# A change to a kernel

A Trainium2 kernel in raw Bass. Each change is traced through the code before it is run; then its result is given, and at the end why.

## The inputs

From the reference program:

~~~python
D_MODEL = 1024
BATCH = 1
SEQ = 256
DEPTH = 2
HEAD_DIM = 64
N_HEADS_A = 8
N_HEADS_B = 8
N_KV_B = 2
GQA_GROUP = N_HEADS_B // N_KV_B
DILATED_BRANCHES = ((128, 1), (512, 4), (2048, 16))
SWA_WINDOW = 128
BLK = 128
ROPE_THETA = 10000.0
D_FF = 3584
N_EXPERTS = 8
TOP_K = 2
RMS_EPS = 1e-5
WIDTH_A = N_HEADS_A * HEAD_DIM
WIDTH_B = N_HEADS_B * HEAD_DIM
KV_WIDTH_B = N_KV_B * HEAD_DIM
MIX_WIDTH = WIDTH_A + WIDTH_B
IN_SIZES = (WIDTH_A, WIDTH_A, WIDTH_A, WIDTH_B, KV_WIDTH_B, KV_WIDTH_B)
IN_WIDTH = sum(IN_SIZES)
IN_SPLITS = tuple(int(c) for c in np.cumsum(IN_SIZES)[:-1])
N_DENSE = (DEPTH + 1) // 2
N_MOE = DEPTH // 2
DEPTH_2 = 1
CTX_LEN = 256
GRID_W = 64
N_HEADS = 8
D_ATTN = N_HEADS * 2 * HEAD_DIM
D_HYENA = D_MODEL
SHORT_CONV = 3
FILTER_EMB = 33
FILTER_ORDER = 64
DECAY_TARGET = 1e-2
FAST_DECAY_PCT = 0.3
SLOW_DECAY_PCT = 1.5
D_FF_2 = 2816
Q_BLOCK = 128
N_MOD = 9
N_PROJ = 3 * D_HYENA + 3 * D_ATTN + 2 * D_MODEL
EPS = 1e-6
_drawn_inputs = setup_inputs
def setup_inputs(seed=0):
    out = dict(first_inputs(seed))
    for name, value in second_inputs(seed + 1).items():
        if name != "x":
            out[name + "_2"] = value
    return out
def setup_inputs(seed=0):
    import zlib
    import numpy as np
    out = dict(_drawn_inputs(seed))
    spreads = {}
    factors = {'mix_norm_a': 3.757,
     'mix_norm_b': 3.913,
     'sinks': 4.783,
     'ffn_norm': 3.191,
     'final_norm': 2.795,
     'b_ada_2': 3.733,
     'norm_g_2': 4.8,
     'hy_conv_b_2': 36.881,
     'filt_b1_2': 4.479,
     'filt_b2_2': 4.377,
     'filt_b3_2': 3.135,
     'filt_freq_2': 8.0,
     'lambda_k1_2': 24.632,
     'subln_g_2': 64.0,
     'lambda_q2_2': 3.835,
     'lambda_k2_2': 6.613}
    for name, (base, spread) in spreads.items():
        noise = np.random.default_rng([zlib.crc32(name.encode()), seed]).standard_normal(out[name].shape)
        drawn = base * np.exp(spread * noise) if base else spread * noise
        out[name] = jnp.asarray(drawn.astype(out[name].dtype))
    for name, factor in factors.items():
        out[name] = (out[name] * factor).astype(out[name].dtype)
    return out
~~~

## The kernel

This version passes the check below. Parts that the changes do not touch are left out, as marked.

~~~python
import math
from contextlib import ExitStack
import numpy as np
import concourse.bass as bass
from concourse import mybir
F32 = mybir.dt.float32
F32R = mybir.dt.float32r
I32 = mybir.dt.int32
U32 = mybir.dt.uint32
ALU = mybir.AluOpType
ACT = mybir.ActivationFunctionType
X = mybir.AxisListType.X
P = 128
SEQ = 256
D = 1024
KC = D // P
TILES = SEQ // P
HD = 64
THETA = 10000.0
FF = 3584
FF2 = 2816
NE = 8
QKV = 2304
BW = 512
FB = 256
NB1 = FF // FB
# ... lines 27 to 59 left out
    first = {k: v for k, v in parts.items()}
    parts = {}
    half = HD // 2
# ... lines 63 to 71 left out
    tt = t[:, None]
# ... lines 73 to 109 left out
def build(nc, t, out, AT1, N1, AT2, N2):
    ctx = ExitStack()
    with ctx:
        def sb(name, shape, dt=F32):
            return ctx.enter_context(nc.sbuf_tensor(name, shape, dt))
# ... lines 115 to 118 left out
        with nc.sbuf_tensor("hTR", [P, KC, SEQ], F32R) as hTR:
            pass
        hT = sb("hT", [P, KC, SEQ])
        with nc.sbuf_tensor("hcTR", [P, KC, SEQ], F32R) as hcTR:
            pass
        hcT = sb("hcT", [P, KC, SEQ])
        with nc.sbuf_tensor("xnR", [P, TILES, D], F32R) as xnR:
            pass
        xn = sb("xn", [P, TILES, D])
        with nc.sbuf_tensor("ringL", [P, 2, KC, BW], F32R) as ringL:
            pass
        ringA = sb("ringA", [P, 2, KC, BW])
        with nc.sbuf_tensor("ringH", [P, 2, KC // 2, BW], F32R) as ringH:
# ... lines 132 to 137 left out
        vcol = sb("vcol", [P, 3, P])
        modT = sb("modT", [P, 6, KC, 2])
        adaS = sb("adaS", [P, 3, 2, KC])
        cT = sb("cT", [P, KC, 32])
# ... lines 142 to 149 stand in the diff
        posi = sb("posi", [P, TILES], I32)
        posf = sb("posf", [P, TILES])
        cosT = sb("cosT", [P, TILES, HD])
        sinT = sb("sinT", [P, TILES, HD])
        small = sb("small", [P, 512])
# ... lines 155 to 161 left out
        with nc.sbuf_tensor("arena", [P, AR_N], F32) as arena:
            pass
        with nc.sbuf_tensor("arenaR", [P, AR_N], F32R) as arenaR:
            pass
        with nc.sbuf_tensor("xs", [P, 2, KC, SEQ], F32R) as xs:
# ... lines 167 to 169 left out
        xgs = sb("xgs", [P, 2, KC, P], F32R)
        As = sb("As", [P, 2, 2, KC // 2, BW], F32R)
        Bs = sb("Bs", [P, FB // P, 2, D], F32R)
        hds = sb("hds", [P, 2, 2, FB // P, P], F32R)
# ... lines 174 to 197 left out
        by_rows = lambda v: v.rearrange("p k n -> p (k n)").rearrange("p (q n) -> p q n", q=FB // P)
        def down_home(p, b):
            return by_rows(xs[:, 0, :, :] if p["name"] == "ff0x" else hTR[:, :, :]), by_rows(ringH[:, b % 2, :, :])
        xgT = ar(0, KC, P)
        ye = arenaR[:, 1024:1024 + D], hTR[:, 0:4, :].rearrange("p k n -> p (k n)")
        sel = ar(2048, TILES, P)
        selg = ar(2304, TILES, P)
        selT = arenaR[:, 2560:2560 + TILES * P].rearrange("p (t s) -> p t s", t=TILES)
# ... lines 206 to 212 stand in the diff
        hs, hd, ha = ar(H0, TILES, D), ar(H0 + 2048, TILES, D), ar(H0 + 4096, TILES, D)
        flt = ar(H0 + 6144, 1024)
# ... lines 215 to 228 left out
        O2 = qraw
# ... lines 230 to 235 stand in the diff
        Kc, Vc = gateG[:, 0:2, :], cs
# ... lines 237 to 247 left out
        ps = ctx.enter_context(nc.psum_tensor("ps", [P, 8, 512], F32))
# ... lines 249 to 254 left out
        ident = k1("ident")
# ... lines 256 to 259 left out
        A_full = [[sem(f"A_full{s}{h}") for h in range(2)] for s in range(2)]
        B_full = [sem(f"B_full{s}") for s in range(2)]
        A_lo_free = sem("A_lo_free")
        tile_done = sem("tile_done")
# ... lines 264 to 271 left out
        silu_done, h_ready, tp_done, hdT_ready, down_done, acc_free = (sem(n) for n in ("silu_done", "h_ready", "tp_done", "hdT_ready", "down_done", "acc_free"))
        A_high, A_split = sem("A_high"), sem("A_split")
        B_high, B_low = sem("B_high"), sem("B_low")
        hd_high = sem("hd_high")
        xs_high, xs_split, xr_high, xr_split, xg_high, xg_split = (sem(n) for n in ("xs_high", "xs_split", "xr_high", "xr_split", "xg_high", "xg_split"))
# ... lines 277 to 282 left out
        cleared, placed, put, rows_back = (sem(n) for n in ("cleared", "placed", "put", "rows_back"))
        gathered, xg_ready, selg_tp, selgT_ready, mixed_back, added = (sem(n) for n in ("gathered", "xg_ready", "selg_tp", "selgT_ready", "mixed_back", "added"))
# ... lines 285 to 297 left out
        ph = {}
# ... lines 299 to 308 left out
        def proj(name, nb, tiles=2, by="both", split=False):
# ... lines 310 to 315 left out
        def ffn(name, nb, times=1, loads=2):
# ... lines 317 to 330 left out
        ADA = {}
# ... lines 332 to 381 left out
        def pairs(eng, nb, first=0, straight=False):
# ... lines 383 to 395 left out
        def blocks(eng, nb, body, head=1):
            m = (nb - 1) // 2
            for i in range(head):
                body(i, 0, False)
                body(i, 1, False)
            with eng.Fori(head, m) as i:
                body(i, 0, False)
# ... lines 403 to 408 stand in the diff
            return e * (8 * p["nb"]) + i * 16 + A_LANDED[p["a"] + u]
        def ffn_count(p, T, e, i, u, tt, back=0):
            return e * (2 * p["nb"]) + i * 4 + (2 * u + (tt + 1) * (2 // T) - 2 * back + p["s"])
        def thru(p, T, e, i, u, tt, back=0):
            return ffn_count(p, T, e, i, u, tt, back) + (p["td"] - p["s"])
        def started(v):
            return not isinstance(v, int) or v > 0
# ... lines 416 to 431 left out
        def _(sp):
# ... lines 433 to 453 left out
            def load_ffn(p, wg, wu, wd, e=0, ring=None, also=None):
                nb = p["nb"]
                vd = wd.rearrange("(k p) n -> p k n", p=P)
                def A(n, i, u):
                    a0 = p["a"] + u
                    for h in range(2):
                        if isinstance(i, int) and i == 0 and a0 - 2 not in SPLIT:
                            half_free(a0, h)
                        else:
                            sp.wait_ge(A_split, e * (2 * nb) + i * 4 + (2 * (p["q"] + u) - 3 + h))
                        sl = slice(4 * h, 4 * h + 4)
                        sp.dma_start(ringA[:, a0 % 2, sl, 0:FB], w2d(wg)[:, sl, bass.ds(n * FB, FB)]).then_inc(A_full[a0 % 2][h], 16)
                        sp.dma_start(ringA[:, a0 % 2, sl, FB:BW], w2d(wu)[:, sl, bass.ds(n * FB, FB)]).then_inc(A_full[a0 % 2][h], 16)
                def B(n, i, u):
                    b0 = p["b"] + u
                    v = e * nb + i * 2 + (b0 - 1)
                    if started(v):
                        sp.wait_ge(B_low, v)
                    sp.dma_start(ringB[:, b0 % 2, :, :], vd[:, bass.ds(n * 2, 2), :]).then_inc(B_full[b0 % 2], 16)
# ... lines 473 to 489 left out
                if nb % 2:
                    A(nb - 1, m, 0)
                    B(nb - 2, m - 1, 1)
                    B(nb - 1, m, 0)
                else:
# ... lines 495 to 542 stand in the diff
            at = 0
# ... lines 544 to 613 left out
        def _(pe):
# ... lines 615 to 641 left out
                nb, T = p["nb"], p["tiles"]
# ... lines 643 to 666 left out
                nb, T = p["nb"], p["tiles"]
# ... lines 668 to 685 left out
            def feed(p, lhs, T, e=0, ready=None, xsm=None, after=None, head=1, leads=True, drains=True, rows=None, turns_free=None, halves=False):
# ... lines 687 to 758 left out
                def body(i, u, last):
                    lead = leads and isinstance(i, int) and i == 0 and u == 0
                    prev = (i, 0) if u else (i - 1, 1)
                    if lead and rows:
                        gu_rows()
                        return
                    gu(i, u, 0)
                    if turns_free and isinstance(i, int):
                        turns_free(2 * i + u)
                    if not lead:
                        turn(*prev)
                    gu(i, u, 1)
                    if last and drains:
                        down(*prev, tts=(0,))
                        turn(i, u)
                        down(*prev, tts=(1,))
                        (down_halves if halves else down)(i, u, weights=down_home(p, p["b"] + u))
                    elif not lead:
                        down(*prev)
                    if after and isinstance(i, int):
# ... lines 779 to 838 stand in the diff
                    for k in range(4):
# ... lines 840 to 852 left out
            def scatter(e, tt):
                if tt == 0:
                    pe.wait_ge(acc_free, e + (moe["f"] + 1))
                    if not isinstance(e, int) or e < NE - 1:
                        pe.wait_ge(xg_ready, 2 * e + 4)
                final = isinstance(e, int) and e == NE - 1
                if final != bool(tt):
                    pe.wait_ge(added, 2 * e + tt)
                bank = 2 if final and tt else 6
                for half in range(2):
                    for q in range(2):
                        last = mm(ps[:, bank + half, :], selT[:, tt, :], ye[q][:, half * 512:(half + 1) * 512], start=q == 0, stop=q == 1)
                last.then_inc(mixed_back, 1)
# ... lines 866 to 899 stand in the diff
                if m in COL_OF:
# ... lines 901 to 910 left out
            def modulation(n, bank=1):
# ... lines 912 to 915 left out
                a0 = ADA[n][0]
# ... lines 917 to 1053 left out
            before, c0 = k1("before"), 2 * NE
# ... lines 1055 to 1063 left out
            with pe.If(pe.value_load(most[0:1, 0:1], min_val=0, max_val=SEQ) < CAP + 1):
# ... lines 1065 to 1068 left out
                expert(NE - 1)
                idle_products(2)
# ... lines 1071 to 1077 stand in the diff
                if n in (1, 2):
                    for hf in range(2):
                        turn_rows("ff0x", n - 1, hf)
            def x_rows_out(n):
                if n == 1:
                    pe.wait_ge(x_ready, XR["moe"])
# ... lines 1084 to 1088 left out
            def context_tile(q):
                p, tt = ph["kvc"], q % 2
                a0 = p["a"] + q // 2
# ... lines 1092 to 1365 left out
        def _(act):
# ... lines 1367 to 1424 left out
                nb, T = p["nb"], p["tiles"]
# ... lines 1426 to 1437 left out
                    act.wait_ge(tile_done, e * (2 * p["nb"]) + i * 4 + TILES_THROUGH[p["a"] + u - 1])
# ... lines 1439 to 1499 left out
            def modulation(n, bank=1):
                act.wait_ge(tile_done, ADA[n][1])
                if n >= 2:
                    act.wait_ge(spread, units_before(n - 1))
                A(arow[:, n % 2, :], ps[:, bank, :], ACT.Copy).then_inc(row_copied, 1)
            def unit_high(e, i, u, h):
                p = ph["moe"]
                act.wait_ge(A_full[(p["a"] + u) % 2][h], unit_landed(p, e, i, u))
                if h == 0:
                    act.wait_ge(A_lo_free, e * NB1 + i * 2 + (p["a"] + u))
# ... lines 1510 to 1531 stand in the diff
                act.wait_ge(B_full[b0 % 2], e * (8 * NB1) + i * 16 + 16 * (b0 // 2 + 1))
                v = ffn_count(p, 2, e, i, u, 1, back)
                if back and started(v):
# ... lines 1535 to 1552 stand in the diff
                A(split_c[0][:, 4 * h:4 * h + 4, :], hcT[:, 4 * h:4 * h + 4, :], ACT.Copy).then_inc(xs_high, 1)
            def rows_part(e, h):
                act.wait_ge(xg_ready, 2 * e + (h + 1))
                A(xgs[:, 0, 4 * h:4 * h + 4, :], xgT[:, 4 * h:4 * h + 4, :], ACT.Copy).then_inc(xg_high, 1)
            def keep_y(e):
                act.wait_ge(down_done, e * (2 * NB1) + (ph["moe"]["s"] + 2 * NB1))
                act.wait_ge(selgT_ready, e + 1)
                A(ye[0], ps[:, 4:6, :].rearrange("p a b -> p (a b)"), ACT.Copy, scale=small[:, 354:355]).then_inc(y_high, 1)
            def expert(e):
                first, final = isinstance(e, int) and e == 0, isinstance(e, int) and e == NE - 1
                def before(n):
                    if n == 0 and final:
# ... lines 1565 to 1600 stand in the diff
            def rope_tables():
                act.wait_ge(vt_copied, 1)
                A(cT[:, :, 0:2].rearrange("p k w -> p w k"), vcol[:, 0, 96:112].rearrange("p (w k) -> p w k", w=2), ACT.Silu).then_inc(c_silu, 1)
# ... lines 1604 to 1742 left out
            with act.If(act.value_load(most[0:1, 0:1], min_val=0, max_val=SEQ) < CAP + 1):
# ... lines 1744 to 1746 left out
                with act.Fori(1, NE - 1) as e:
                    expert(e)
                expert(NE - 1)
# ... lines 1750 to 1756 stand in the diff
                for h in range(2):
                    context_high(h)
            def acc_squares(nm, *turned):
                act.wait_ge(*turned)
                act.wait_ge(down_done, ph[nm]["s"] + 2 * NB2)
                squares(lambda tt: ps[:, 4 + 2 * tt:6 + 2 * tt, :].rearrange("p a b -> p (a b)"), 1, 1e-6)
            def x_rows(n):
                if n == 1:
                    act.wait_ge(x_ready, XR["moe"])
# ... lines 1766 to 1969 left out
        def _(dve):
# ... lines 1971 to 2027 left out
                nb, T = p["nb"], p["tiles"]
# ... lines 2029 to 2050 left out
            def feed(p, T, e=0, ahead=False, head=1, leads=True, drains=True, after=None, within=None, split_rows=None, settles=True):
# ... lines 2052 to 2058 left out
                def body(i, u, last):
# ... lines 2060 to 2072 left out
                    for tt in range(T):
                        buf = tt if T == 2 else u
# ... lines 2075 to 2085 left out
                    else:
                        dve.wait_ge(B_high, e * nb + i * 2 + (p["b"] + u + 1))
                        V.tensor_tensor(Bs[:, :, 1, :], ringB[:, (p["b"] + u) % 2, :, :], f32(Bs[:, :, 0, :]), ALU.subtract).then_inc(B_low, 1)
                    if after and isinstance(i, int):
                        after(2 * i + u)
                blocks(dve, nb, body, head)
                if drains and settles:
# ... lines 2093 to 2114 stand in the diff
                hi, lo = (Bs[:, :, 0, :], Bs[:, :, 1, :]) if dst is None else dst
                V.tensor_tensor(lo, ringB[:, (p["b"] + u) % 2, :, :], f32(hi), ALU.subtract).then_inc(B_low, 1)
            def acc(tt):
                return ps[:, 4 + 2 * tt:6 + 2 * tt, :].rearrange("p a b -> p (a b)")
            def one_hot(e, n, gated):
                flat = lambda v: v[:, bass.ds(e, 1), :].rearrange("p o t -> p (o t)")
# ... lines 2121 to 2153 left out
            def rows_part(e, h):
                dve.wait_ge(xg_high, 2 * e + (h + 1))
                V.tensor_tensor(xgs[:, 1, 4 * h:4 * h + 4, :], xgT[:, 4 * h:4 * h + 4, :], f32(xgs[:, 0, 4 * h:4 * h + 4, :]), ALU.subtract).then_inc(xg_split, 1)
            def expert(e):
                first, final = isinstance(e, int) and e == 0, isinstance(e, int) and e == NE - 1
# ... lines 2159 to 2210 stand in the diff
                dve.wait_ge(xs_high, 2 * ph["ff0c"]["xc"] + h + 1)
# ... lines 2212 to 2219 stand in the diff
            def post(name, src, g, stream, signal):
                dve.wait_ge(nrm_std, SQ[name])
# ... lines 2222 to 2453 left out
            with dve.If(dve.value_load(most[0:1, 0:1], min_val=0, max_val=SEQ) < CAP + 1):
# ... lines 2455 to 2465 left out
                    add(NE - 1, tt)
# ... lines 2467 to 2486 stand in the diff
                    dve.wait_ge(gcol_ready, e + 1)
# ... lines 2488 to 2497 stand in the diff
                for h in range(2):
                    context_low(h)
            dve.sem_inc(x_ready, 1)
            def x_rows(n):
                if n == 0:
                    dve.wait_ge(nrm_std, SQ["final"])
# ... lines 2504 to 2801 left out
~~~

## The check

Each version is built for the chip and then run in the instruction-level simulator with its race detector on. The run must end, and the outputs must be finite and agree with the reference within bounds. A version can fail by a data race, a semaphore race, a deadlock, NaN or inf, wrong values, a read of memory that it has not written, or a refusal by the build. The simulator fills memory that was never written with NaN and refuses most reads of bytes that still belong to an earlier tile. The race detector takes semaphore waits and drains, with what follows from them, as order. Queue order serves between TensorE's matmuls and transposes, except in the row-tile case below; on another engine it does not order a compute instruction's write after an earlier compute instruction's read, whatever the distance. It also counts as data races, when nothing orders them, two engines on one PSUM bank and 32-partition quadrant, reads included; two matmuls from different row tiles of one tiling mode into one bank and quadrant; and two Pool instructions in which different Q7 cores both read or both write the same 16 partitions, the cores being counted from each operand's start partition. A wait on an engine's compute instruction covers its earlier compute instructions. Most reads of SBUF or PSUM bytes last written under another tensor's name are refused, padding included.

## Change 1, to the kernel above

~~~diff
--- before.py
+++ after.py
@@ -142,8 +142,8 @@
         arow = sb("arow", [P, 2, BW])
         sinkr = sb("sinkr", [P, 2, 8])
         rout = sb("rout", [P, KC, NE])
-        sg = sb("sg", [P, 2, FB])
-        hh = sb("hh", [P, 2, FB])
+        sgh = sb("sgh", [P, 2, 2, FB])
+        sg, hh = sgh[:, 0, :, :], sgh[:, 1, :, :]
         ss = sb("ss", [P, 4])
         std = sb("std", [P, 4])
         rr = sb("rr", [P, 4])
@@ -206,7 +206,8 @@
         chosen = ar(2816, TILES, NE)
         xrow = xn[:, 0, :]
         blank = ar(18192, 256)
-        sgW, hhW = (hT[:, k:k + 4, :].rearrange("p k n -> p (k n)").rearrange("p (t n) -> p t n", t=TILES) for k in (0, 4))
+        hidden = sgh[:, :, :, :].rearrange("p a u n -> p (a u n)")
+        hiddenW = hT[:, :, :].rearrange("p k n -> p (k n)").rearrange("p (t n) -> p t n", t=TILES)
         KF = ar(0, 5, D)
         c2 = ar(5120, N2)
         H0 = 5120 + N2
@@ -230,6 +231,8 @@
         SGh, SGd = xn[:, :, :], ar(4096, TILES, D)
         split_u = [arenaR[:, o:o + 2048].rearrange("p (k n) -> p k n", k=KC) for o in (2048, 4096)]
         split_h = [hcTR, hTR]
+        four = lambda v: v.rearrange("p k n -> p (k n)").rearrange("p (u l q c) -> p u l q c", u=2, l=2, q=2)
+        PAIRS = [[hds, four(hTR[:, 4:8, :])], [four(hTR[:, 0:4, :]), four(hcTR[:, 0:4, :])]]
         split_c = [xnR[:, :, :].rearrange("p t n -> p (t n)").rearrange("p (k n) -> p k n", k=KC), hcTR]
         split_x = [xs[:, 1, :, :], hTR]
         x_tok = ar(0, TILES, D)
@@ -403,6 +406,25 @@
                 body(i, 1, False)
             for n in range(2 * m, nb):
                 body(m, n % 2, n == nb - 1)
+        WIDE = 12
+        def past(n):
+            return n // 2, n % 2
+        def pair_home(g, tt=0):
+            return PAIRS[tt][g % 2 if g >= 0 else -1 - g]
+        def pair_count(e, g):
+            return e * (2 * NB1) + (4 * g + 4 + ph["moe"]["s"])
+        def gate_ends(n):
+            return n == WIDE or n < WIDE and n % 4 == 1
+        def up_ends(n):
+            return n == WIDE + 1 or n < WIDE and n % 4 == 3
+        def turned_at(n):
+            return {0: -1, 4: 0, 5: 1, 8: 2, 9: 3, 12: 4, 13: 5}.get(n)
+        def late_home(n):
+            if n == 2:
+                return by_rows(xgs[:, :, :, :].rearrange("p l k n -> p (l k) n")), by_rows(ringH[:, ph["moe"]["b"] % 2, :, :])
+            return by_rows(As[:, n, 0, :, :]), by_rows(As[:, n, 1, :, :])
+        def home_before(g):
+            return -1 if g <= 0 else -2 if g == 1 else 4 if g == 6 else g - 2
         def unit_landed(p, e, i, u):
             if isinstance(e, int) and isinstance(i, int):
                 return A_LANDED[p["a"] + e * p["nb"] + 2 * i + u]
@@ -495,48 +517,46 @@
                     B(nb - 1, m - 1, 1)
             def load_experts(p, wg, wu, wd):
                 nb = p["nb"]
-                def A(e, i, u):
+                def A(e, n):
+                    i, u = past(n)
                     a0 = p["a"] + u
                     for h in range(2):
-                        if isinstance(e, int) and e == 0 and isinstance(i, int) and i == 0:
+                        if isinstance(e, int) and e == 0 and i == 0:
                             half_free(a0, h)
                         else:
                             sp.wait_ge(A_split, e * (2 * nb) + i * 4 + (2 * (p["q"] + u) - 3 + h))
-                        sl = slice(4 * h, 4 * h + 4)
-                        sp.dma_start(ringA[:, a0 % 2, sl, :], w2d((wg, wu)[u](e))[:, sl, bass.ds(i * BW, BW)]).then_inc(A_full[a0 % 2][h], 16)
+                        ring = ringA[:, a0 % 2, 4 * h:4 * h + 4, :]
+                        if n < WIDE:
+                            w, j = w2d((wg, wu)[i % 2](e)), 2 * u + h
+                            sp.dma_start(ring.rearrange("p (k c) n -> p k (c n)", k=2), w[:, 2 * j:2 * j + 2, n // 4 * 2 * BW:(n // 4 + 1) * 2 * BW]).then_inc(A_full[a0 % 2][h], 16)
+                        else:
+                            sp.dma_start(ring, w2d((wg, wu)[u](e))[:, 4 * h:4 * h + 4, i * BW:(i + 1) * BW]).then_inc(A_full[a0 % 2][h], 16)
                 def B(e, i, u):
                     n, b0 = i * 2 + u, p["b"] + u
                     v = e * nb + i * 2 + (b0 - 1)
                     if started(v):
                         sp.wait_ge(B_low, v)
                     sp.dma_start(ringB[:, b0 % 2, :, :], wd(e).rearrange("(k p) n -> p k n", p=P)[:, bass.ds(n * 2, 2), :]).then_inc(B_full[b0 % 2], 16)
-                def pairs_of(e, first, last):
-                    with sp.Fori(first, last) as i:
-                        for u in range(2):
-                            A(e, i, u)
-                            B(e, i - 1, u)
                 def rows_of_next(e):
                     sp.wait_ge(tile_done, e * (2 * nb) + (p["td"] + 2))
                     sp.dma_start(xrow, taken[bass.ds(e * P + P, P), :]).then_inc(rows_back, 16)
-                def rest(e):
-                    pairs_of(e, 1, 4)
-                    if isinstance(e, int) and e == 0:
-                        sp.wait_ge(put, 16 * 2 * TILES)
-                    rows_of_next(e)
-                    pairs_of(e, 4, nb // 2)
-                def start(e):
-                    for u in range(2):
-                        A(e, 0, u)
-                        B(e - 1, nb // 2 - 1, u)
-                for u in range(2):
-                    A(0, 0, u)
-                rest(0)
+                def units(e):
+                    for n in range(nb):
+                        A(e, n)
+                        if n < 4 and not (isinstance(e, int) and e == 0):
+                            B(e - 1, *past(n + nb - 4))
+                        elif n >= 4:
+                            B(e, *past(n - 4))
+                        if n == 7 and not (isinstance(e, int) and e == NE - 1):
+                            if isinstance(e, int) and e == 0:
+                                sp.wait_ge(put, 16 * 2 * TILES)
+                            rows_of_next(e)
+                units(0)
                 with sp.Fori(1, NE - 1) as e:
-                    start(e)
-                    rest(e)
-                start(NE - 1)
-                pairs_of(NE - 1, 1, nb // 2)
-                B(NE - 1, nb // 2 - 1, 0)
+                    units(e)
+                units(NE - 1)
+                for n in range(nb - 4, nb - 1):
+                    B(NE - 1, *past(n))
                 return lambda: B(NE - 1, nb // 2 - 1, 1)
             rows = [("attn_norm", 16), ("ffn_norm", 16), ("mix_norm_a", 8), ("mix_norm_b", 8), ("norm_g_2", 48),
                     ("c_2", 8), ("c_ctx_2", 8), ("hy_bias_2", 8)]
@@ -779,60 +799,75 @@
                         after(2 * i + u)
                 blocks(pe, nb, body, head)
             moe = ph["moe"]
-            def gate_or_up(e, i, u, h, T, lhs, ready, rows_split_):
+            def slot(e, n, h, T, lhs, ready, rows_split_):
+                i, u = past(n)
+                wide = n < WIDE
+                up = i % 2 if wide else u
+                if h == 0 and (u == 0 or not wide):
+                    before = pair_count(e, i - 1 - up if wide else 5)
+                    if T == 1 and not up:
+                        pe.wait_ge(silu_done, before)
+                        if n == 0 and not (isinstance(e, int) and e == 0):
+                            pe.wait_ge(selgT_ready, e)
+                    elif T == 1:
+                        pe.wait_ge(h_ready, before)
+                        pe.wait_ge(hdT_ready, before if wide else pair_count(e, 4))
+                    elif not up:
+                        pe.wait_ge(h_ready, before)
+                        pe.wait_ge(hdT_ready, before)
+                    else:
+                        pe.wait_ge(silu_done, pair_count(e, i))
+                pe.wait_ge(A_split, e * (2 * NB1) + i * 4 + (2 * (moe["q"] + u) + h + 1))
+                if i == 0 and h == 0:
+                    pe.wait_ge(rows_split_, ready + u)
                 for tt in range(T):
-                    bank = u if T == 1 else 2 * u + tt
-                    if h == 0:
-                        full, half = ffn_count(moe, 2, e, i - 1, 1, 1), ffn_count(moe, 2, e, i, 0, tt, 1)
-                        if T == 2 and u == 0 and started(half):
-                            pe.wait_ge(hdT_ready, half)
-                        if started(full):
-                            pe.wait_ge(h_ready if u else silu_done, full)
-                    if tt == 0:
-                        pe.wait_ge(A_split, e * (2 * NB1) + i * 4 + (2 * (moe["q"] + u) + h + 1))
-                        if isinstance(i, int) and i == 0 and u == 0:
-                            pe.wait_ge(rows_split_, ready + h)
-                    for k in range(4 * h, 4 * h + 4):
-                        for n, (l, r) in enumerate(((0, 0), (0, 1), (1, 0))):
-                            m = mm(ps[:, bank, :], lhs(l, tt, k), As[:, h, r, k % 4, :], start=k == 0 and n == 0, stop=k == KC - 1 and n == 2)
+                    bank = 2 * up if T == 1 else 2 * tt
+                    for kk in range(2 if wide else 4):
+                        k = 2 * (2 * u + h) + kk if wide else 4 * h + kk
+                        for j, (l, r) in enumerate(((0, 0), (0, 1), (1, 0))):
+                            for c in range(2 if wide else 1):
+                                m = mm(ps[:, bank + c, :], lhs(l, tt, k), As[:, h, r, 2 * kk + c if wide else kk, :], start=k == 0 and j == 0, stop=k == KC - 1 and j == 2)
                     if h == 1:
                         m.then_inc(tile_done, 2 // T)
                 if h == 0:
                     m.then_inc(A_lo_free, 1)
-            def turn_part(e, i, u, T, bank=2, follows=True):
+            def turn_pair(e, g, T):
+                pe.wait_ge(h_ready, pair_count(e, g + 1 if g in (0, 2, 4) else g))
                 for tt in range(T):
-                    pe.wait_ge(h_ready, ffn_count(moe, T, e, i, 1, tt))
-                    v = ffn_count(moe, T, e, i, u, tt, 1)
-                    if follows and started(v):
-                        pe.wait_ge(hdT_ready, v)
-                    for q in range(2):
-                        src = hh[:, u, q * P:(q + 1) * P] if T == 1 else hhW[:, tt, u * FB + q * P:u * FB + (q + 1) * P]
-                        m = tr(ps[:, bank if T == 1 else tt, q * P:(q + 1) * P], src, ident)
-                    m.then_inc(tp_done, 2 // T)
-            def down_part(e, i, u, T, weights=None, qs=range(2)):
-                first = isinstance(i, int) and i == 0 and u == 0
+                    b = abs(g) % 2 if g >= 0 else 0
+                    bank = (2 if T == 1 else 2 * tt) + b
+                    src = hidden if T == 1 else hiddenW[:, tt, :]
+                    for c in range(2 * (FB // P)):
+                        m = tr(ps[:, bank, c * P:(c + 1) * P], src[:, b * BW + c * P:b * BW + (c + 1) * P], ident)
+                    m.then_inc(tp_done, 4 // T)
+            def down_part(e, i, u, T, weights=None):
+                first = i == 0 and u == 0
                 for tt in range(T):
                     if first and tt == 0:
                         pe.wait_ge(acc_free, e + moe["f"])
-                    pe.wait_ge(hdT_ready, ffn_count(moe, T, e, i, u, tt))
                     if tt == 0:
+                        pe.wait_ge(hdT_ready, pair_count(e, i))
                         pe.wait_ge(B_low, e * NB1 + i * 2 + (moe["b"] + u + 1))
-                    for q in qs:
+                    for q in range(2):
                         for n, (l, r) in enumerate(((0, 0), (0, 1), (1, 0))):
                             for half in range(2):
-                                m = mm(ps[:, 4 + 2 * tt + half, :], hds[:, u if T == 1 else tt, l, q, :], (Bs[:, q, r, :] if weights is None else weights[r][:, q, :])[:, half * 512:(half + 1) * 512],
+                                m = mm(ps[:, 4 + 2 * tt + half, :], pair_home(i, tt)[:, u, l, q, :], (Bs[:, q, r, :] if weights is None else weights[r][:, q, :])[:, half * 512:(half + 1) * 512],
                                        start=first and q == 0 and n == 0, stop=q == 1 and n == 2, skip_group_check=True)
-                    if 1 in qs:
-                        m.then_inc(down_done, 2 // T)
+                    m.then_inc(down_done, 2 // T)
             def all_tokens(e):
-                def body(i, u, last):
+                for n in range(NB1):
                     for h in range(2):
-                        gate_or_up(e, i, u, h, 2, split_stream, 1, xr_split)
-                    if u:
-                        for part in range(2):
-                            turn_part(e, i, part, 2)
-                            down_part(e, i, part, 2)
-                blocks(pe, NB1, body)
+                        slot(e, n, h, 2, split_stream, 1, xr_split)
+                    if n >= 4 or not (isinstance(e, int) and e == 0):
+                        down_part(e, *past(n - 4), 2)
+                    if n < WIDE and up_ends(n):
+                        turn_pair(e, n // 2 - 1, 2)
+                        turn_pair(e, n // 2, 2)
+                    if n == WIDE + 1:
+                        turn_pair(e, 6, 2)
+                if isinstance(e, int) and e == NE - 1:
+                    for n in range(NB1 - 4, NB1):
+                        down_part(e, *past(n), 2)
             def gather_first():
                 pe.wait_ge(sel_ready, 1)
                 for half in range(2):
@@ -866,34 +901,31 @@
             def expert(e):
                 first, final = isinstance(e, int) and e == 0, isinstance(e, int) and e == NE - 1
                 def after(n):
-                    if n in (2, 3) and not first:
-                        scatter(e - 1, n - 2)
-                    if n == NB1 - 2:
+                    if n in (4, 5) and not first:
+                        scatter(e - 1, n - 4)
+                    if n == WIDE:
                         pe.wait_ge(selg_ready, e + 1)
                         for tt in range(TILES):
-                            last = tr(ps[:, 3, tt * P:(tt + 1) * P], selg[:, tt, :], ident)
+                            last = tr(ps[:, 1, tt * P:(tt + 1) * P], selg[:, tt, :], ident)
                         last.then_inc(selg_tp, 1)
                         if not final:
                             turn_taken(e + 1)
-                def body(i, u, last):
-                    lead = first and isinstance(i, int) and i == 0
-                    gate_or_up(e, i, u, 0, 1, lambda l, tt, k: xgs[:, l, k, :], 2 * e + 1, xg_split)
-                    if not lead:
-                        turn_part(e, i - 1, u, 1)
-                    gate_or_up(e, i, u, 1, 1, lambda l, tt, k: xgs[:, l, k, :], 2 * e + 1, xg_split)
-                    if last and final:
-                        down_part(e, i - 1, u, 1, qs=(0,))
-                        turn_part(e, i, 0, 1)
-                        pe.wait_ge(selgT_ready, e + 1)
-                        turn_part(e, i, 1, 1, 3, False)
-                        down_part(e, i - 1, u, 1, qs=(1,))
-                        down_part(e, i, 0, 1, down_home(moe, moe["b"]))
-                        down_part(e, i, 1, 1)
-                    elif not lead:
-                        down_part(e, i - 1, u, 1)
-                    if isinstance(i, int):
-                        after(2 * i + u)
-                blocks(pe, NB1, body, 2)
+                for n in range(NB1):
+                    for h in range(2):
+                        slot(e, n, h, 1, lambda l, tt, k: xgs[:, l, k, :], 2 * e + 1, xg_split)
+                        g = turned_at(n)
+                        if h == 0 and g is not None and not (first and n == 0):
+                            turn_pair(e, g, 1)
+                    if n >= 4 or not first:
+                        down_part(e, *past(n - 4), 1)
+                    after(n)
+                if final:
+                    down_part(e, 5, 0, 1, late_home(0))
+                    pe.wait_ge(selgT_ready, e + 1)
+                    turn_pair(e, 6, 1)
+                    down_part(e, 5, 1, 1, late_home(1))
+                    down_part(e, 6, 0, 1, late_home(2))
+                    down_part(e, 6, 1, 1)
             def spread_row(n, bank=1):
                 m, half = n // 2, n % 2
                 pe.wait_ge(row_copied, n + 1)
@@ -1071,7 +1103,8 @@
                 for tt in range(TILES):
                     scatter(NE - 1, tt)
             with pe.Else():
-                with pe.Fori(0, NE - 1) as e:
+                all_tokens(0)
+                with pe.Fori(1, NE - 1) as e:
                     all_tokens(e)
                 all_tokens(NE - 1)
             def x_rows(n):
@@ -1510,22 +1543,22 @@
                 else:
                     act.wait_ge(tile_done, e * (2 * NB1) + i * 4 + TILES_THROUGH[p["a"] + u - 1])
                 A(As[:, h, 0, :, :], ringA[:, (p["a"] + u) % 2, 4 * h:4 * h + 4, :], ACT.Copy).then_inc(A_high, 1)
-            def part_high(e, i, u, T, bank=2):
+            def pair_high(e, g, T):
+                act.wait_ge(tp_done, pair_count(e, g))
+                act.wait_ge(down_done, pair_count(e, home_before(g)))
+                b = g % 2 if g >= 0 else 0
+                for tt in range(T):
+                    bank = (2 if T == 1 else 2 * tt) + b
+                    A(pair_home(g, tt)[:, :, 0, :, :], ps[:, bank, :].rearrange("p (u q c) -> p u q c", u=2, q=2), ACT.Copy).then_inc(hd_high, 4 // T)
+            def gate_silu(e, n, T):
                 p = ph["moe"]
+                i, u = past(n)
+                act.wait_ge(tile_done, thru(p, 2, e, i, u, 1))
+                act.wait_ge(tp_done, pair_count(e, i - 1 if n < WIDE else 4 if T == 1 else 5))
+                w = 2 * BW if n < WIDE else BW
                 for tt in range(T):
-                    act.wait_ge(tp_done, ffn_count(p, T, e, i, u, tt))
-                    v = ffn_count(p, T, e, i, u, tt, 3 - T)
-                    if started(v):
-                        act.wait_ge(down_done, v)
-                    A(hds[:, u if T == 1 else tt, 0, :, :].rearrange("p a b -> p (a b)"), ps[:, bank if T == 1 else tt, 0:FB], ACT.Copy).then_inc(hd_high, 2 // T)
-            def gate_silu(e, i, T):
-                p = ph["moe"]
-                for tt in range(T):
-                    act.wait_ge(tile_done, thru(p, T, e, i, 0, tt))
-                    v = ffn_count(p, 2, e, i - 1, 1, 1)
-                    if started(v):
-                        act.wait_ge(h_ready, v)
-                    A(sg[:, :, :].rearrange("p u n -> p (u n)") if T == 1 else sgW[:, tt, :], ps[:, tt, :], ACT.Silu).then_inc(silu_done, 4 // T)
+                    src = ps[:, 2 * tt:2 * tt + 2, :].rearrange("p a b -> p (a b)")[:, 0:w]
+                    A((hidden if T == 1 else hiddenW[:, tt, :])[:, 0:w], src, ACT.Silu).then_inc(silu_done, (8 if n < WIDE else 4) // T)
             def down_high(e, i, u, dst=None, back=1):
                 p = ph["moe"]
                 b0 = p["b"] + u
@@ -1535,18 +1568,19 @@
                     act.wait_ge(down_done, v)
                 A(Bs[:, :, 0, :] if dst is None else dst, ringB[:, b0 % 2, :, :], ACT.Copy).then_inc(B_high, 1)
             def all_tokens(e):
-                def body(i, u, last):
-                    nxt = (i + 1, 0) if u else (i, 1)
+                for n in range(NB1):
                     for h in range(2):
-                        unit_high(e, *nxt, h)
-                    if u == 0:
-                        gate_silu(e, i, 2)
-                        down_high(e, i, 0)
-                    else:
-                        part_high(e, i, 0, 2)
-                        down_high(e, i, 1)
-                        part_high(e, i, 1, 2)
-                blocks(act, NB1, body)
+                        unit_high(e, *past(n + 1), h)
+                    if gate_ends(n):
+                        gate_silu(e, n, 2)
+                    if up_ends(n):
+                        for g in (6,) if n > WIDE else (n // 2 - 1, n // 2):
+                            pair_high(e, g, 2)
+                    if n >= 3 or not (isinstance(e, int) and e == 0):
+                        down_high(e, *past(n - 3))
+                if isinstance(e, int) and e == NE - 1:
+                    for n in range(NB1 - 3, NB1):
+                        down_high(e, *past(n))
             def context_high(h):
                 act.wait_ge(nt_act, 4 * (call["ff0c"] + 1))
                 act.wait_ge(nt_dve, 4 * (call["ff0c"] + 1))
@@ -1565,36 +1599,37 @@
                         act.wait_ge(gathered, 2 * NE)
                     if n in (0, 1) and final:
                         context_high(n)
-                    if n == 2 and not first:
+                    if n == 4 and not first:
                         keep_y(e - 1)
-                def body(i, u, last):
-                    if isinstance(i, int):
-                        before(2 * i + u)
-                    lead = first and isinstance(i, int) and i == 0
-                    nxt = (i + 1, 0) if u else (i, 1)
-                    if not lead:
-                        part_high(e, i - 1, u, 1)
-                    if last and final:
-                        down_high(e, i, 0, down_home(ph["moe"], ph["moe"]["b"])[0], 0)
-                        unit_high(e, *nxt, 0)
-                        part_high(e, i, 0, 1)
-                        part_high(e, i, 1, 1, 3)
-                        down_high(e, i, 1, None, 2)
-                        unit_high(e, *nxt, 1)
-                        return
+                p = ph["moe"]
+                for n in range(NB1):
+                    before(n)
+                    nxt, end = past(n + 1), n == NB1 - 1
+                    g = turned_at(n)
+                    if g is not None and not (first and n == 0):
+                        pair_high(e, g, 1)
+                    if end and final:
+                        act.wait_ge(A_lo_free, e * NB1 + nxt[0] * 2 + (p["a"] + nxt[1]))
+                        down_high(e, 5, 0, late_home(0)[0], 0)
+                        act.wait_ge(tile_done, thru(p, 2, e, 6, 1, 1))
+                        down_high(e, 5, 1, late_home(1)[0], 0)
+                        pair_high(e, 6, 1)
+                        down_high(e, 6, 0, late_home(2)[0], 0)
+                        down_high(e, 6, 1, None, 4)
+                        for h in range(2):
+                            act.wait_ge(down_done, ffn_count(p, 2, e, 5, h, 1))
+                            unit_high(e, *nxt, h)
+                        continue
                     unit_high(e, *nxt, 0)
-                    if last and not final:
+                    if end:
                         rows_part(e + 1, 0)
-                    if u == 0:
-                        gate_silu(e, i, 1)
+                    if gate_ends(n):
+                        gate_silu(e, n, 1)
                     unit_high(e, *nxt, 1)
-                    if last and not final:
+                    if end:
                         rows_part(e + 1, 1)
-                    if u:
-                        down_high(e, i, 0)
-                    elif not lead:
-                        down_high(e, i - 1, 1)
-                blocks(act, NB1, body, 2)
+                    if n >= 3 or not first:
+                        down_high(e, *past(n - 3))
                 if final:
                     keep_y(e)
             col = lambda r: (lambda k: vcol[:, 0, r + k:r + k + 1])
@@ -1750,7 +1785,8 @@
             with act.Else():
                 act.wait_ge(pn_lo, PN["ffn1"]["lo"] + 2)
                 x_parts(hT, None, xr_high)
-                with act.Fori(0, NE - 1) as e:
+                all_tokens(0)
+                with act.Fori(1, NE - 1) as e:
                     all_tokens(e)
                 all_tokens(NE - 1)
                 act.wait_ge(rows_back, 16 * (NE - 1))
@@ -2093,22 +2129,23 @@
                     dve.wait_ge(down_done, e * (2 * nb) + (p["s"] + 2 * nb))
             def unit_low(e, i, u, h):
                 A_parts(ph["moe"], e, i, u, h)
-            def part_low(e, i, u, T, bank=2):
-                flat = lambda v: v.rearrange("p a b -> p (a b)")
+            def pair_low(e, g, T):
+                dve.wait_ge(hd_high, pair_count(e, g))
+                b = g % 2 if g >= 0 else 0
                 for tt in range(T):
-                    buf = u if T == 1 else tt
-                    dve.wait_ge(hd_high, ffn_count(ph["moe"], T, e, i, u, tt))
-                    V.tensor_tensor(flat(hds[:, buf, 1, :, :]), ps[:, bank if T == 1 else tt, 0:FB], f32(flat(hds[:, buf, 0, :, :])), ALU.subtract).then_inc(hdT_ready, 2 // T)
-            def gate_times_up(e, i, T):
+                    bank = (2 if T == 1 else 2 * tt) + b
+                    home = pair_home(g, tt)
+                    V.tensor_tensor(home[:, :, 1, :, :], ps[:, bank, :].rearrange("p (u q c) -> p u q c", u=2, q=2), f32(home[:, :, 0, :, :]), ALU.subtract).then_inc(hdT_ready, 4 // T)
+            def gate_times_up(e, n, T):
                 p = ph["moe"]
+                i, u = past(n)
+                dve.wait_ge(silu_done, pair_count(e, i))
+                dve.wait_ge(tile_done, thru(p, 2, e, i, u, 1))
+                w = 2 * BW if n < WIDE else BW
                 for tt in range(T):
-                    dve.wait_ge(silu_done, ffn_count(p, T, e, i, 1, tt))
-                    dve.wait_ge(tile_done, thru(p, T, e, i, 1, tt))
-                    v = ffn_count(p, 2, e, i - 1, 1, 1)
-                    if started(v):
-                        dve.wait_ge(tp_done, v)
-                    flat = lambda w: w[:, :, :].rearrange("p u n -> p (u n)")
-                    V.tensor_tensor(flat(hh) if T == 1 else hhW[:, tt, :], flat(sg) if T == 1 else sgW[:, tt, :], ps[:, 1 if T == 1 else 2 + tt, :], ALU.mult).then_inc(h_ready, 4 // T)
+                    b = 2 if T == 1 else 2 * tt
+                    v = (hidden if T == 1 else hiddenW[:, tt, :])[:, 0:w]
+                    V.tensor_tensor(v, v, ps[:, b:b + 2, :].rearrange("p a b -> p (a b)")[:, 0:w], ALU.mult).then_inc(h_ready, (8 if n < WIDE else 4) // T)
             def down_low(e, i, u, dst=None):
                 p = ph["moe"]
                 dve.wait_ge(B_high, e * NB1 + i * 2 + (p["b"] + u + 1))
@@ -2159,52 +2196,49 @@
                 def after(n):
                     if n in (0, 1) and final:
                         context_low(n)
-                    if n == 2 and not first:
+                    if n == 4 and not first:
                         add(e - 1, 0)
                     if n == 3 and first:
                         places()
-                    if n == 4:
+                    if n == 7:
                         if not first:
                             dve.wait_ge(selg_tp, e)
                         one_hot(e, e + 2, True)
-                    if n == NB1 - 2 and not final:
+                    if n == WIDE and not final:
                         dispatch(e + 1)
-                def body(i, u, last):
-                    lead = first and isinstance(i, int) and i == 0
-                    nxt = (i + 1, 0) if u else (i, 1)
-                    if isinstance(i, int) and i == 1 and u == 0 and not first:
+                for n in range(NB1):
+                    nxt, end = past(n + 1), n == NB1 - 1
+                    if n == 4 and not first:
                         y_low(e - 1)
-                    if last:
+                    if end:
                         gate_sums(e)
-                    if not lead:
-                        part_low(e, i - 1, u, 1)
-                    if isinstance(i, int) and i == 2 and u == 0 and not first:
+                    g = turned_at(n)
+                    if g is not None and not (first and n == 0):
+                        pair_low(e, g, 1)
+                    if n == 6 and not first:
                         add(e - 1, 1)
-                    if last and final:
-                        gate_times_up(e, i, 1)
-                        down_low(e, i, 0, down_home(ph["moe"], ph["moe"]["b"]))
-                        part_low(e, i, 0, 1)
-                        part_low(e, i, 1, 1, 3)
-                        down_low(e, i, 1)
+                    if end and final:
+                        down_low(e, 5, 0, late_home(0))
+                        gate_times_up(e, n, 1)
+                        down_low(e, 5, 1, late_home(1))
+                        pair_low(e, 6, 1)
+                        down_low(e, 6, 0, late_home(2))
+                        down_low(e, 6, 1)
                         unit_low(e, *nxt, 0)
                         y_low(e)
                         unit_low(e, *nxt, 1)
-                        return
+                        continue
                     unit_low(e, *nxt, 0)
-                    if last and not final:
+                    if end:
                         rows_part(e + 1, 0)
-                    if u:
-                        gate_times_up(e, i, 1)
+                    if up_ends(n):
+                        gate_times_up(e, n, 1)
                     unit_low(e, *nxt, 1)
-                    if last and not final:
+                    if end:
                         rows_part(e + 1, 1)
-                    if u:
-                        down_low(e, i, 0)
-                    elif not lead:
-                        down_low(e, i - 1, 1)
-                    if isinstance(i, int):
-                        after(2 * i + u)
-                blocks(dve, NB1, body, 3)
+                    if n >= 3 or not first:
+                        down_low(e, *past(n - 3))
+                    after(n)
                 if final:
                     dve.wait_ge(down_done, e * (2 * NB1) + (ph["moe"]["s"] + 2 * NB1))
             def context_low(h):
@@ -2212,8 +2246,8 @@
                 V.tensor_tensor(hcTR[:, 4 * h:4 * h + 4, :], hcT[:, 4 * h:4 * h + 4, :], f32(split_c[0][:, 4 * h:4 * h + 4, :]), ALU.subtract).then_inc(xs_split, 1)
             def gate_sums(e):
                 dve.wait_ge(selg_tp, e + 1)
-                V.tensor_reduce(small[:, 354:355], ps[:, 3, 0:TILES * P], X, ALU.add)
-                V.tensor_scalar(selT[:, :, :].rearrange("p a b -> p (a b)"), ps[:, 3, 0:TILES * P], 0.0, None, ALU.is_gt).then_inc(selgT_ready, 1)
+                V.tensor_reduce(small[:, 354:355], ps[:, 1, 0:TILES * P], X, ALU.add)
+                V.tensor_scalar(selT[:, :, :].rearrange("p a b -> p (a b)"), ps[:, 1, 0:TILES * P], 0.0, None, ALU.is_gt).then_inc(selgT_ready, 1)
             def y_low(e):
                 dve.wait_ge(y_high, e + 1)
                 V.scalar_tensor_tensor(ye[1], ps[:, 4:6, :].rearrange("p a b -> p (a b)"), small[:, 354:355], f32(ye[0]), ALU.mult, ALU.subtract).then_inc(acc_free, 1)
@@ -2467,20 +2501,7 @@
                 dve.wait_ge(added, TILES * NE)
             with dve.Else():
                 places()
-                def all_tokens(e):
-                    def body(i, u, last):
-                        nxt = (i + 1, 0) if u else (i, 1)
-                        if u:
-                            gate_times_up(e, i, 2)
-                        for h in range(2):
-                            unit_low(e, *nxt, h)
-                        if u == 0:
-                            down_low(e, i, 0)
-                        else:
-                            part_low(e, i, 0, 2)
-                            down_low(e, i, 1)
-                            part_low(e, i, 1, 2)
-                    blocks(dve, NB1, body)
+                def add_all(e):
                     dve.wait_ge(down_done, e * (2 * NB1) + (p["s"] + 2 * NB1))
                     dve.wait_ge(acc_free, e + 1)
                     V.tensor_copy(gcol, gates[:, bass.ds(e, 1), :].rearrange("p o t -> p (o t)")).then_inc(gcol_ready, 1)
@@ -2488,10 +2509,28 @@
                     for tt in range(TILES):
                         last = V.scalar_tensor_tensor(x[:, tt, :], acc(tt), gcol[:, tt:tt + 1], x[:, tt, :], ALU.mult, ALU.add)
                     last.then_inc(acc_free, 1)
+                def all_tokens(e):
+                    for n in range(NB1):
+                        if n == 4 and not (isinstance(e, int) and e == 0):
+                            add_all(e - 1)
+                        if up_ends(n):
+                            gate_times_up(e, n, 2)
+                        for h in range(2):
+                            unit_low(e, *past(n + 1), h)
+                        if up_ends(n):
+                            for g in (6,) if n > WIDE else (n // 2 - 1, n // 2):
+                                pair_low(e, g, 2)
+                        if n >= 3 or not (isinstance(e, int) and e == 0):
+                            down_low(e, *past(n - 3))
+                    if isinstance(e, int) and e == NE - 1:
+                        for n in range(NB1 - 3, NB1):
+                            down_low(e, *past(n))
+                        add_all(e)
                 for h in range(2):
                     unit_low(0, 0, 0, h)
                 x_parts(hT, 0, xr_high, xr_split)
-                with dve.Fori(0, NE - 1) as e:
+                all_tokens(0)
+                with dve.Fori(1, NE - 1) as e:
                     all_tokens(e)
                 all_tokens(NE - 1)
                 dve.wait_ge(acc_free, 1 + NE)
~~~

### Trace

1. The hunks, in order.
 - `sg` and `hh` become slices of one `sgh`.
 - `hidden`/`hiddenW` replace `sgW`/`hhW`.
 - `PAIRS` adds homes in `hds`, `hTR` and `hcTR`.
 - New helpers: `past`, `pair_home`, `pair_count`, `turned_at`, `late_home`, `home_before`.
 - SP: expert loads are unrolled into 14 units, wide ones for n < 12, with B four units behind.
 - PE: `slot`, `turn_pair`, `down_part`; gate in banks 0-1, up in 2-3, `selg` turned in bank 1.
 - ACT: `pair_high`, `gate_silu`, new order in `expert` and `all_tokens`.
 - DVE: `pair_low`, in-place `gate_times_up`, new order; `gate_sums` reads bank 1; `add_all`.

2. Names and space. `sgh` is [P,2,2,256], 1024 words, equal to the old `sg` plus `hh`, so there is no growth. `hidden` flattens it; the three-index uses of `sg` still fit the slices. First writer in the experts is ACT `gate_silu` at n=1, which waits `tp_done` at pair_count(0,-1) = s, all earlier transposes of `hh`. Closed.

3. SP, unit layout. For n=0 (i=0, u=0) the halves take j=0,1, K chunks 0-1 and 2-3 of 1024 gate columns; n=1 takes chunks 4-7; n=2,3 the same for up. n=12 and n=13 take columns 6*512 to 3584 of gate and up. The ring view `(k c) n -> k (c n)` puts chunk kk, column half c at row 2*kk+c, and `slot` reads `As[:, h, r, 2 * kk + c, :]`. They agree. `A_full` still gains 16 per half per unit.

4. SP, B order. For e=0, B runs at n=4..13 for units 0..9; the next expert's n=0..3 loads `past(10..13)` of e-1. B of unit n-4 waits `B_low` of unit n-6, split by DVE at its n-3. ACT wants it at n-1, after A(n). No cycle there.

5. PSUM banks with T=1. Gate at n=4 waits `silu_done` at pair_count(e,1) = s+8, the first silu. Up at n=6 waits `h_ready` and `hdT_ready` at pair 1. Transposes use bank 2 for even g and for g = -1, and bank 3 for the other odd g, while gate units run in 0-1. Does bank 1 clash with `selg`? It is turned at n=12, when gate uses only bank 0; the next n=0 waits `selgT_ready` at e. The Trainium skill says engines must be kept apart by bank and quadrant, and these waits do so.

6. Counts per expert. Silu and multiply add 8, 8, 8, 4 = 28; `tp_done`, `hd_high` and `hdT_ready` add 4 for each of 7 pairs = 28; `down_done` adds 2 for each of 14 units = 28. So pair_count(e,-1) = 28e + s is the end of expert e-1, on every one of these semaphores.

7. Operands. `V.tensor_tensor(v, v, ps...)` has one PSUM input and one SBUF input in place, legal on VectorE. The `pair_high` output is [P,2,2,128], strided, matching the PSUM view. `four(hTR[:, 4:8, :])` has 4*256 = 1024 elements = 2*2*2*128. `ye[1]` is `hTR[:, 0:4]`, so pairs in chunks 4-7 do not touch it.

8. Expert 0 by hand. n=4: pair 0 is turned; `pair_high(0,0)` has home_before(0) = -1, so it waits `down_done` at s, already true. n=5: pair 1, -2, s-4, true. n=8: pair 2 waits pair 0, downs at PE n=4,5. n=9: pair 3 waits pair 1, downs n=6,7. n=12: pair 4 waits pair 2, n=8,9. n=13: pair 5 waits pair 3, n=10,11. PE ends n=13 with `down_part` of unit 9, so `down_done` = s + 20. Pair 6 and units 10..13 are left to the next expert.

9. Expert 1, n=0. `turned_at(0)` is -1, and `first` is false, so ACT calls `pair_high(1, -1, 1)`. Its first wait is `tp_done` at 28+s, met once PE turns pair -1 after slot(0) half 0. Its second is `act.wait_ge(down_done, pair_count(e, home_before(g)))`. `home_before` begins `return -1 if g <= 0`, so home_before(-1) = -1 and the wait is `down_done` >= 28 + s.

10. Can `down_done` reach 28+s before that copy? It stands at s+20. PE at n=0 can do unit 10 (pair -2 = pair 5 of e-1, ready, provided B_low arrived), to s+22. Unit 11 could reach s+24. Unit 12 is `down_part(1, -1, 0)`, which waits `hdT_ready` at pair_count(1,-1) = 28+s. `hdT_ready` gets its last 4 from DVE `pair_low(1,-1)`, which waits `hd_high` at 28+s, which only this same `pair_high` increments. So the copy waits for units 12 and 13, whose input is the copy. The cycle is closed inside one pair: ACT `pair_high` -> DVE `pair_low` -> PE `down_part` -> ACT.

11. Might another increment fill the gap? `down_done` in the expert path comes only from `m.then_inc(down_done, 2 // T)`, 2 per unit with T=1, and units of expert 1 come after units 10..13. The previous user of `hds` is pair 4, whose downs end at 28-8 = s+20, but the value asked for is s+28. In fact PE stops earlier: ACT, being in order and stuck before `unit_high(..., past(1), 0)`, starves slot(1). The stop does not depend on timing.

12. Final expert tail. `home_before(6)` = 4, so pair 6 there waits only units 8,9, already done. That place is sound, which isolates the fault to g=-1 for e = 1..7.

13. The `Else` path does not use g=-1. It has another weakness: `hTR` is released before `hT` is allocated, which suggests the same bytes, and `hiddenW` covers all of `hT` while pair homes lie in `hTR`. Silu at n=5 would then overwrite pair 1's home before units 2,3 are read at n=6,7. That branch runs only if some expert takes more than CAP tokens; the routing counts are not given, and 256 tokens with top 2 of 8 average 64.

14. Weighing. The unit layout, banks and counts close. The expected branch reaches expert 1 and stops at `pair_high(e, -1)`, which waits for downs that need its own output; this holds on every schedule. The clobber in the other branch is met only if overflow occurs. The forecast is a hang.

Verdict before the run: it deadlocks (chance of passing: 3 in 100).

### Result

The version deadlocked.

~~~text
DeadlockException: Deadlock detected!
simulate(): machine quiescent with 5 timeline(s) still parked — deadlock:
  Core 0: DVE waits for ACT, ACT waits for PE, PE waits for DVE.
  The program has branches, so an instruction said to be still to come may never run.
  Core 0: DVE is stuck at I-17126 (EventSemaphore, just before kernel.py:2138): hd_high (Sem158) is 52 and must be >= 56. ACT I-13799 (Activation, kernel.py:1552) would add 4, but comes 1 instruction after I-13798, where ACT is stuck; 94 more instructions would add to it.
  Core 0: ACT is stuck at I-13798 (EventSemaphore, just before kernel.py:1552): down_done (Sem152) is 50 and must be >= 56. PE I-4193 (Matmult, kernel.py:854) adds 2 on each pass of its loop, and PE is stuck in that loop at I-4198; 149 more instructions would add to it.
  Core 0: PE is stuck at I-4198 (RegisterAlu, just before kernel.py:829): A_split (Sem155) is 86 and must be >= 87. DVE I-17131 (TensorTensor, kernel.py:2083) would add 1, but comes 3 instructions after I-17126, where DVE is stuck; 221 more instructions would add to it.
  Core 0: PL is stuck at I-12883 (DMACopy, kernel.py:1387): pn_lo (Sem140) is 22 and must be >= 24. DVE I-18125 (TensorScalarPtr, kernel.py:2551) would add 1, but comes 565 instructions after I-17126, where DVE is stuck; 5 more instructions would add to it.
  Core 0: SP is stuck at I-456 (DMACopy, kernel.py:531): A_split (Sem155) is 86 and must be >= 87. DVE I-17131 (TensorTensor, kernel.py:2083) would add 1, but comes 3 instructions after I-17126, where DVE is stuck; 221 more instructions would add to it.
~~~

## Trying a fix

Step 10 found it. ACT needs `down_done` 56 and has 50; DVE needs `hd_high` 56 and has 52. Pair -1 goes into `hds`, last used by the previous expert's pair 4, so `home_before(-1)` must give -3 (a count of 48); pair 0 keeps -1.

~~~diff
--- before.py
+++ after.py
@@ -425,5 +425,5 @@
             return by_rows(As[:, n, 0, :, :]), by_rows(As[:, n, 1, :, :])
         def home_before(g):
-            return -1 if g <= 0 else -2 if g == 1 else 4 if g == 6 else g - 2
+            return -1 if g == 0 else -2 if g == 1 else 4 if g == 6 else g - 2
         def unit_landed(p, e, i, u):
             if isinstance(e, int) and isinstance(i, int):
~~~

The wait becomes 28e + s - 8, reached when the previous expert's units 8 and 9 are done, before the copy's own dependents; their reads of `hds` stay ordered before it. Pair 0 still waits for units 12 and 13. No space or count changes. The risk is what the hang hid: the unrolled tail of the last expert, bank users in left-out lines, and the overflow branch, which the `hd_high` step of 4 indicates is not taken. Chance of passing: 77 in 100.

The patched version passed the check.

The pass confirms that pair -1 needed only the end of units 8 and 9; the patched version was not run on a chip. The patch cures the fault: it adds no order and gives up no part of the change, since pairs 0 to 6 keep their waits. The branch for all tokens was likely not run, so the homes that step 13 doubts there, in `hTR`, stay unproven.

## Why change 1 failed

A copy into a reused buffer waits for the buffer's previous readers, never for a count that only its own consumers can complete. The rule follows from the code's own waits. Before the change, `part_high` took its count from `ffn_count(p, T, e, i, u, tt, 3 - T)`. With T = 1 that is two units back, the previous user of the same half of `hds`, and the count is linear in e and i, so it held across the seam between experts too. The Trainium skill's architecture page has the engines synchronise only through semaphores, so a chip would hang too.

The trace in hindsight. The trace's forecast of a hang was right, and steps 9 to 11 decided it. Step 12 also holds: the last expert's tail passed with its wait unchanged.

Step 13 rested on an inference, that `hTR` and `hT` share bytes, and left open whether the `Else` branch is taken, since `CAP` and the routing are not printed. The stuck copy adds 4, which is `4 // T` with T = 1, so this run was in the gathered-rows branch. The patched version leaves the other branch's lines alone and still has that doubt; the pass does not settle it.

To carry over. When a loop's leftover item is carried into the next trip under a special index, work out the buffer-free wait for that index by hand and check that it names the slot's previous user, not the item itself.
